# A change to a kernel

A Trainium2 kernel in raw Bass for eight cores. Each change is traced through the code before it is run; then its result is given, and at the end why.

## The inputs

From the reference program:

~~~python
D_MODEL = 1024
BATCH = 2
SEQ = 8192
DEPTH = 2
N_META = 16
CONV_WIDTH = 3
N_HEADS = 16
HEAD_DIM = 64
N_KV_HEADS = 4
Q_PER_KV = N_HEADS // N_KV_HEADS
WINDOW = 128
BLOCK = 128
ROPE_THETA = 10000.0
N_GROUPS = 4
EXPERTS_PER_GROUP = 8
N_EXPERTS = N_GROUPS * EXPERTS_PER_GROUP
TOP_K = 2
D_EXPERT = 256
N_A_LAYERS = DEPTH // 2
N_B_LAYERS = DEPTH - N_A_LAYERS
NORM_EPS = 1e-5
NEG_INF = -1e30
kernel_name = "yoco_shortconv_swa_sink_hier_moe"
def setup_inputs(seed: int = 0) -> dict:
    key = jax.random.key(seed)
    ks = jax.random.split(key, 21)
    D, F, E, G = D_MODEL, D_EXPERT, N_EXPERTS, N_GROUPS
    nrm = lambda k, s, sc: jax.random.normal(k, s, jnp.float32) * sc
    gain = lambda k, s: 1.0 + 0.02 * jax.random.normal(k, s, jnp.float32)
    return {
        "x": nrm(ks[0], (BATCH, SEQ, D), 1.0),
        "meta_tokens": nrm(ks[1], (N_META, D), 1.0),
        "conv_norm_g": gain(ks[2], (N_A_LAYERS, D)),
        "conv_w_in": nrm(ks[3], (N_A_LAYERS, D, 3 * D), D ** -0.5),
        "conv_w": nrm(ks[4], (N_A_LAYERS, CONV_WIDTH, D), CONV_WIDTH ** -0.5),
        "conv_w_out": nrm(ks[5], (N_A_LAYERS, D, D), D ** -0.5),
        "kv_norm_g": gain(ks[6], (D,)),
        "w_kv": nrm(ks[7], (D, 2 * N_KV_HEADS * HEAD_DIM), D ** -0.5),
        "attn_norm_g": gain(ks[8], (N_B_LAYERS, D)),
        "w_q": nrm(ks[9], (N_B_LAYERS, D, N_HEADS * HEAD_DIM), D ** -0.5),
        "w_o": nrm(ks[10], (N_B_LAYERS, N_HEADS * HEAD_DIM, D), (N_HEADS * HEAD_DIM) ** -0.5),
        "sinks": nrm(ks[11], (N_B_LAYERS, N_HEADS), 0.5),
        "ffn_norm_g": gain(ks[12], (DEPTH, D)),
        "router_group_w": nrm(ks[13], (DEPTH, D, G), D ** -0.5),
        "router_group_b": nrm(ks[14], (DEPTH, G), 0.01),
        "router_expert_w": nrm(ks[15], (DEPTH, D, E), D ** -0.5),
        "router_expert_b": nrm(ks[16], (DEPTH, E), 0.01),
        "w_gate": nrm(ks[17], (DEPTH, E, D, F), D ** -0.5),
        "w_up": nrm(ks[18], (DEPTH, E, D, F), D ** -0.5),
        "w_down": nrm(ks[19], (DEPTH, E, F, D), F ** -0.5),
        "final_norm_g": gain(ks[20], (D,)),
    }
~~~

## The kernel

This version passes the check below. Parts that the changes do not touch are left out, as marked.

~~~python
import numpy as np
from contextlib import ExitStack
import concourse.bass as bass
import concourse.mybir as mybir
from concourse.bass_utils import run_bass_kernel_spmd
F32 = mybir.dt.float32
BF16 = mybir.dt.bfloat16
ALU = mybir.AluOpType
AF = mybir.ActivationFunctionType
AX = mybir.AxisListType
D = 1024
NCH = 8
SEQ = 8192
NMETA = 16
HALO = 130
OWN = 2048
TT = HALO + OWN
NKV = TT - 2
NKB = NKV // 128
NE = 32
EPS = 1e-5
TW = 256
SAME_ENGINE_SYNC = True
CAP = 160
OVROWS = 2048
NSLOT = 32 * CAP + 16 * OVROWS
I32 = mybir.dt.int32
U16 = mybir.dt.uint16
def n_overflow(T):
    top = -(-(T - CAP) // 128)
    best = 0
    for k in range(1, 33):
        if k * (CAP + 1) > 2 * T:
            break
        best = max(best, min(k + (2 * T - k * (CAP + 1)) // 128, k * top))
    return best
CST = {}
NCST = 0
for _k, _n in (("base", 32), ("rest", 32), ("delta", 32), ("turn", 32), ("w4", 4), ("w32", 32), ("thr", 16), ("j", 40), ("i32", 32), ("one32", 32),
# ... lines 40 to 45 stand in the diff
L1_TILES = [(HALO + TW * k, TW) for k in range(OWN // TW)]
def tile_idx(t0):
    return 0 if t0 < HALO else 1 + (t0 - HALO) // TW
class Buf:
    __slots__ = ("name", "w", "r")
    def __init__(self, name):
        self.name = name
        self.w = None
        self.r = {}
class Tracker:
    def __init__(self, nc, es, same_engine_sync=True):
        self.nc = nc
        self.eng = {"pe": nc.tensor, "act": nc.scalar, "dve": nc.vector, "pool": nc.gpsimd, "sp": nc.sync}
        self.sem = {k: es.enter_context(nc.semaphore("s_" + k)) for k in ("pe", "act", "dve", "pool")}
        self.tick = {k: 0 for k in self.sem}
        self.waited = {}
        self.dsem = {}
        self.es = es
        self.same = same_engine_sync
        self.nwait = 0
        self.bounds = {}
    def bound(self, n):
        if n not in self.bounds:
            self.bounds[n] = self.nc.gpsimd.to_reg(n)
        return self.bounds[n]
# ... lines 71 to 93 left out
    def op(self, eng, fn, reads=(), writes=()):
        self.deps(eng, reads, writes)
        ins = fn(self.eng[eng])
        self.tick[eng] += 1
        t = self.tick[eng]
        ins.then_inc(self.sem[eng], 1)
        for b in reads:
            b.r[eng] = t
        for b in writes:
            b.w = (eng, t)
            b.r = {}
        return t
    def new_dsem(self, name):
        if name not in self.dsem:
            self.dsem[name] = [self.es.enter_context(self.nc.semaphore("d_" + name)), 0]
    def dma(self, queue, dsem, items):
        self.new_dsem(dsem)
        for (_, _, reads, writes) in items:
            self.deps(queue, reads, writes)
        sem = self.dsem[dsem][0]
        for (o, i, _, _) in items:
            self.eng[queue].dma_start(out=o, in_=i).then_inc(sem, 16)
            self.dsem[dsem][1] += 16
        cnt = self.dsem[dsem][1]
        for (_, _, reads, writes) in items:
            for b in reads:
                b.r[dsem] = cnt
            for b in writes:
                b.w = (dsem, cnt)
                b.r = {}
    def idma(self, dsem, items):
        self.new_dsem(dsem)
        for (_, _, _, _, _, reads, writes) in items:
# ... lines 127 to 135 left out
        for (_, _, _, _, _, reads, writes) in items:
# ... lines 137 to 141 left out
    def barrier(self, skip=()):
        for cons in ("pe", "act", "dve", "pool", "sp"):
# ... lines 144 to 149 left out
    def final_wait(self, dsems):
        for dn in dsems:
            s, cnt = self.dsem[dn]
            self._wait("sp", dn, cnt)
def build_program(debug=None):
    nc = bass.Bass("TRN2", target_bir_lowering=False)
    def din(name, shape, dt=F32):
        return nc.dram_tensor(name, list(shape), dt, kind="ExternalInput").ap()
    xT = din("xT", [D, TT])
    gains_d = din("gains", [128, 6, 8])
    ident_d = din("ident", [128, 128])
    w_in_d = din("w_in", [8, 128, 3 * D])
    cw_d = din("cw", [128, 8, 3])
    w_out_d = din("w_out", [D, D])
    wk_d = din("wk", [128, 2048])
    wv_d = din("wv", [128, 2048])
    wq_d = din("wq", [128, 8192])
    wo_d = din("wo", [128, 8192])
    sinkrow_d = din("sinkrow", [4, 512])
    vsink_d = din("vsink", [128, 128])
    mask_d = din("mask", [128, 256])
    cos_d = din("cos", [128, NKV])
    sin_d = din("sin", [128, NKV])
    kbias_d = din("kbias", [128, NKB])
    wr_d = din("wr", [2, D, 36])
    rb_d = din("rb", [2, 128, 36])
    wcat_d = [din("wcat%d" % l, [NE * 128, 6144]) for l in range(2)]
    cst_d = din("cst", [128, NCST])
# ... lines 178 to 183 stand in the diff
        tr = Tracker(nc, es, same_engine_sync=SAME_ENGINE_SYNC)
        _cnt = [0]
        def sb(stack, name, shape, dt):
            _cnt[0] += 1
            return stack.enter_context(nc.sbuf_tensor("sb%d_%s" % (_cnt[0], name), list(shape), dt))
        h = sb(es, "h", [128, NCH, TT], F32)
        hB = [Buf("h%d" % i) for i in range(9)]
        gains = sb(es, "gains_sb", [128, 6, 8], F32)
        ident = sb(es, "ident_sb", [128, 128], F32)
        onesb = sb(es, "onesb", [128, 128], BF16)
        epsb = sb(es, "epsb", [128, 1], F32)
        cB = Buf("consts")
        ps = es.enter_context(nc.psum_tensor("psb", [128, 4096], F32))
        psum = [ps[:, 512 * i:512 * (i + 1)] for i in range(8)]
        PB = [Buf("ps%d" % i) for i in range(8)]
        def ph(bank, half, n=256, parts=128):
            return psum[bank][0:parts, half * 256: half * 256 + n]
        xT3 = xT.rearrange("(c p) t -> p c t", p=128)
        tr.dma("pool", "xTa", [(h[:, :, 0:HALO], xT3[:, :, 0:HALO], (), hB[0:1])])
        tr.dma("sp", "init", [
            (gains[:], gains_d[:], (), [cB]),
            (ident[:], ident_d[:], (), [cB]),
        ])
        cst = sb(es, "cst_sb", [128, NCST], F32)
        identb = sb(es, "identb", [128, 128], BF16)
        triu = sb(es, "triu", [128, 128], BF16)
        ones1 = sb(es, "ones1", [128, 128], BF16)
        slot = [sb(es, "slot%d" % i, [128, NKB, 2], I32) for i in range(2)]
        slotw = [sb(es, "slotw%d" % i, [128, NKB, 2], F32) for i in range(2)]
        cnt = [sb(es, "cnt%d" % i, [128, 32], F32) for i in range(2)]
        slB = [Buf("slot%d" % i) for i in range(2)]
        cntB = [Buf("cnt%d" % i) for i in range(2)]
        xsB = [Buf("xs%d" % i) for i in range(4)]
        ysB = []
# ... lines 218 to 223 stand in the diff
            return arB[a // 1024:-(-b // 1024)]
        def slotB(p):
            return AR(p * 6144, (p + 1) * 6144)
        flat = arena[:, :, :].rearrange("p a b -> p (a b)")
        o_rx = [sb(es, "o_rx%d" % i, [128, NOV[i]], I32) for i in range(2)]
        o_rw = [sb(es, "o_rw%d" % i, [128, NOV[i]], I32) for i in range(2)]
        ovB = [Buf("ovf%d" % i) for i in range(2)]
        tr.dma("sp", "init", [(cst[:], cst_d[:], (), [cB])])
        def cc(k):
            a, n = CST[k]
            return cst[:, a:a + n]
        c_base, c_rest, c_delta, c_turn, c_w4, c_w32, c_thr, c_j, c_i32, c_one32, c_p = [
            cc(k) for k in ("base", "rest", "delta", "turn", "w4", "w32", "thr", "j", "i32", "one32", "p")]
        tr.op("dve", lambda e: e.tensor_copy(out=identb[:], in_=ident[:]), reads=[cB], writes=[cB])
        tr.op("dve", lambda e: e.tensor_copy(out=triu[:], in_=cc("triu")), reads=[cB], writes=[cB])
        tr.op("dve", lambda e: e.memset(ones1[:], 1.0), writes=[cB])
        tr.op("dve", lambda e: e.memset(onesb[:], 1.0 / D), writes=[cB])
        tr.op("dve", lambda e: e.memset(epsb[:], EPS), writes=[cB])
        def rmsnorm_stages(st, t0, n, gi, out_fn, xnB, scratch):
            sq, sqB, rstd, tB = scratch
            hb = hB[tile_idx(t0)]
            bank = st["ss"]
            def SQ(lo_, hi_):
                for c in range(lo_, hi_):
# ... lines 248 to 250 left out
            def SS(lo_, hi_):
                for c in range(lo_, hi_):
                    k = c % len(sq)
                    tr.op("pe", lambda e: e.matmul(ph(bank, 0, n), lhsT=onesb[:], rhs=sq[k][:, :n],
                                                   start=(c == 0), stop=(c == NCH - 1)),
                          reads=[sqB[k], cB], writes=[PB[bank]])
            def RS():
                tr.op("act", lambda e: e.activation(out=rstd[:, :n], in_=ph(bank, 0, n), func=AF.Ln,
                                                    bias=epsb[:, 0:1], scale=1.0),
                      reads=[cB], writes=[tB, PB[bank]])
                tr.op("act", lambda e: e.activation(out=rstd[:, :n], in_=rstd[:, :n], func=AF.Exp, scale=-0.5),
                      reads=[], writes=[tB])
            def XN():
                for c in range(NCH):
                    tr.op("dve", lambda e: e.scalar_tensor_tensor(out=out_fn(c), in0=h[:, c, t0:t0 + n],
                                                                  scalar=gains[:, gi, c:c + 1], in1=rstd[:, :n],
                                                                  op0=ALU.mult, op1=ALU.mult),
                          reads=[hb, tB, cB], writes=[xnB])
            return [lambda: SQ(0, 4), lambda: SS(0, 4), lambda: SQ(4, 8), lambda: (SS(4, 8), RS()), XN]
        def rmsnorm(st, t0, n, gi, out_fn, xnB, scratch):
            for f_ in rmsnorm_stages(st, t0, n, gi, out_fn, xnB, scratch):
                f_()
        def norm_scratch(stack, k=4):
            sq = [sb(stack, "sq%d" % i, [128, TW], BF16) for i in range(k)]
            sqB = [Buf("sq%d" % i) for i in range(k)]
            rstd = sb(stack, "rstd", [128, TW], F32)
            return (sq, sqB, rstd, Buf("nrm"))
        def wload(dst, src, wbuf):
            return [(dst[:, c, :], src[c * 128:(c + 1) * 128, :], (), [wbuf]) for c in range(NCH)]
        def dump_h():
# ... lines 281 to 290 stand in the diff
                cw = sb(st_, "cw", [128, 8, 3], F32)
                wB = Buf("convw")
                wB2 = Buf("convw2")
                def wcol(j, c, part):
                    a = (c * 3 + part) * 128
                    return arena[:, j // 2, (j % 2) * 3072 + a:(j % 2) * 3072 + a + 128]
                tr.dma("sp", "cwl", [(cw[:], cw_d[:], (), [wB])])
                wjB = [Buf("w_in%d" % j) for j in range(8)]
                for j in range(8):
                    if j == 1:
                        tr.dma("pool", "xTb0", [(h[:, :, HALO:HALO + TW], xT3[:, :, HALO:HALO + TW], (), hB[1:2])])
                    tr.dma("pool", "wA%d" % j, [(arena[:, j // 2, (j % 2) * 3072:(j % 2) * 3072 + 3072], w_in_d[j], (), [wjB[j]])])
                def load_xt(k):
                    tr.dma("pool", "xTb%d" % k, [(h[:, :, HALO + TW * k:HALO + TW * (k + 1)], xT3[:, :, HALO + TW * k:HALO + TW * (k + 1)],
                                                  (), [hB[1 + k]])])
                load_xt(1)
                tr.dma("pool", "wAo", wload(w_out, w_out_d, wB2))
                for k in range(2, OWN // TW):
# ... lines 309 to 314 stand in the diff
                ns = norm_scratch(st_)
                xn = [sb(st_, "xnA%d" % i, [128, NCH, TW], BF16) for i in range(2)]
                xnB = [Buf("xnA%d" % i) for i in range(2)]
                gcs = [sb(st_, "gcs%d" % i, [128, TW], F32) for i in range(2)]
                gcB = [Buf("gcs%d" % i) for i in range(2)]
                u = sb(st_, "u", [128, NCH, TW + 2], F32)
                uB = [Buf("u%d" % j) for j in range(NCH)]
                cv = [sb(st_, "cv_%d" % i, [128, TW], F32) for i in range(4)]
                gbs = [sb(st_, "gbs_%d" % i, [128, TW], F32) for i in range(4)]
                cvB = [Buf("cv_%d" % i) for i in range(4)]
                gbB = [Buf("gbs_%d" % i) for i in range(4)]
                y = [sb(st_, "y%d" % i, [128, NCH, TW], BF16) for i in range(2)]
                yB = [Buf("y%d" % i) for i in range(2)]
                tr.op("dve", lambda e: e.memset(u[:, :, 0:2], 0.0), writes=uB)
                S = dispatch_setup(st_, 0, L0_MOE_TILES, 1)
                psA = {"ss": 6}
                tiles = L0_CONV_TILES
                NT = len(tiles)
                def NORM(ti):
                    t0, n = tiles[ti]
                    return rmsnorm_stages(psA, t0, n, 0, lambda c: xn[ti % 2][:, c, :n], xnB[ti % 2], ns)
                def J_pe(ti, j):
                    t0, n = tiles[ti]
                    p2 = ti % 2
                    bA, bB = 2 * (j % 2), 2 * (j % 2) + 1
                    for part, (bank, half) in enumerate(((bA, 0), (bA, 1), (bB, 0))):
                        for c in range(NCH):
                            tr.op("pe", lambda e: e.matmul(ph(bank, half, n), lhsT=wcol(j, c, part), rhs=xn[p2][:, c, :n],
                                                           start=(c == 0), stop=(c == NCH - 1)),
                                  reads=[wjB[j], xnB[p2]] + AR(3072 * j, 3072 * j + 3072), writes=[PB[bank]])
# ... lines 345 to 377 left out
                def WOUT(ti, jos):
# ... lines 379 to 381 left out
                    for jo in jos:
                        bank = 4 + jo % 2
                        for c in range(NCH):
                            tr.op("pe", lambda e: e.matmul(ph(bank, 0, n), lhsT=w_out[:, c, jo * 128:(jo + 1) * 128],
                                                           rhs=y[p2][:, c, :n], start=(c == 0), stop=(c == NCH - 1)),
                                  reads=[wB2, yB[p2]], writes=[PB[bank]])
                        tr.op("dve", lambda e: e.tensor_tensor(out=h[:, jo, t0:t0 + n], in0=ph(bank, 0, n),
                                                               in1=h[:, jo, t0:t0 + n], op=ALU.add),
                              reads=[hb], writes=[hb, PB[bank]])
# ... lines 391 to 393 left out
                seq = [(ti, j) for ti in range(NT) for j in range(NCH)]
                plan = {}
                for d in range(NT):
                    k0 = 8 * (d + 1)
                    plan.setdefault(k0 + 3, []).append(lambda d=d: WOUT(d, range(0, 4)))
                    plan.setdefault(k0 + 4, []).append(lambda d=d: WOUT(d, range(4, 8)))
                    for i, f_ in enumerate(dispatch(0, d, S, 7, 7)):
                        plan.setdefault(k0 + 5 + i, []).append((i, f_))
                def lagged(k, fn, lag):
                    if 0 <= k - lag < len(seq):
                        fn(*seq[k - lag])
                nst = None
                last = max(plan)
                for k in range(last + 1):
                    if k < len(seq):
                        ti, j = seq[k]
                        if j == 0:
                            nst = NORM(ti + 1) if ti + 1 < NT else None
                        J_pe(ti, j)
                        E1(ti, j)
                    lagged(k, E2, 1)
                    lagged(k, E3, 2)
                    lagged(k, E4, 3)
                    if k < len(seq) and nst is not None and j in slot_:
                        nst[slot_[j]]()
                    todo = plan.get(k, [])
                    for f_ in [f for f in todo if not isinstance(f, tuple)]:
# ... lines 421 to 426 stand in the diff
                overflow_setup(st_, 0, S, u[:].rearrange("p c x -> p (c x)"), uB)
                tr.barrier(skip=WE)
        def dispatch_setup(st_, l, tiles, gi, ns=None, x32=None, nxr=4):
            NB = sum(n // 128 for (_, n) in tiles)
            S = {}
            S["tiles"], S["gi"], S["NB"] = tiles, gi, NB
            S["wr"] = sb(st_, "wr", [128, NCH, 36], F32)
            S["rb"] = sb(st_, "rb", [128, 36], F32)
            S["rB"] = Buf("routerw")
            tr.dma("sp", "wr%d" % l, [
                (S["wr"][:], wr_d[l].rearrange("(c p) f -> p c f", p=128), (), [S["rB"]]),
                (S["rb"][:], rb_d[l], (), [S["rB"]]),
            ])
            S["ns"] = norm_scratch(st_) if ns is None else ns
            S["xn32"], S["xn32B"] = (sb(st_, "xn32", [128, NCH, TW], F32)[:, :, :], Buf("xn32")) if x32 is None else x32
            S["nxr"] = nxr
            S["xnb"] = sb(st_, "xnb", [128, NCH, TW], BF16)
            S["xnbB"] = Buf("xnb")
            S["lgT"] = sb(st_, "lgT", [36, TW], F32)
            S["lgTB"] = Buf("lgT")
            S["xr"] = [sb(st_, "xr%d" % i, [128, D], BF16) for i in range(nxr)]
            S["xrB"] = [Buf("xr%d" % i) for i in range(nxr)]
            for k, w in (("lg", 36), ("gmax", 1), ("gm", 4), ("gsh", 4), ("gsum", 1), ("em", 32), ("sel1", 32),
                         ("sel2", 32), ("v1", 1), ("v2", 1), ("tm", 1), ("dv", 1), ("den", 1), ("val", 32),
                         ("tt", 32), ("pos", 32)):
# ... lines 452 to 458 left out
        def dispatch(l, ti, S, b_ss, b_rt):
# ... lines 460 to 511 left out
            def PICK_group(gl, el):
# ... lines 513 to 515 left out
                A(lambda e: e.activation(out=T("gsh"), in_=T("gsh"), func=AF.Exp))
# ... lines 517 to 533 left out
            def PICK_sum():
                V(lambda e: e.tensor_tensor(out=S["selb"][:, 0:nb, :], in0=T("sel1"), in1=T("sel2"), op=ALU.add))
                V(lambda e: e.tensor_tensor(out=T("dv"), in0=T("v2"), in1=T("v1"), op=ALU.subtract))
                A(lambda e: e.activation(out=T("dv"), in_=T("dv"), func=AF.Exp))
# ... lines 538 to 599 left out
        def overflow_setup(st_, l, S, spare=None, spareB=()):
# ... lines 601 to 645 left out
        def phase_moe(l, tiles, gi, final_gi=None, routed=False):
            with ExitStack() as st_:
# ... lines 648 to 651 left out
                w = [arena[:, i, :] for i in range(NW)]
                wB = [slotB(i) for i in range(NW)]
                wo1 = sb(st_, "wov", [128, 6144], BF16)
                wo = [arena[:, 3, :], wo1[:, :]]
                woB = [slotB(3), [Buf("wov")]]
# ... lines 657 to 665 left out
                if not routed:
                    with ExitStack() as s2:
# ... lines 668 to 672 left out
                        tr.barrier(skip=WE)
                O = {"rx": o_rx[l], "rw": o_rw[l], "B": ovB[l]}
                with ExitStack() as s2:
# ... lines 676 to 694 left out
                    def load_x(e):
                        p = e % 3
                        if e % 4 == 0:
                            g, q = e // 4, (e // 4) % 2
                            tr.dma("sp", "xh%d" % q, [(xh[q][:].bitcast(U16), xs[4096 + g * 128:4096 + (g + 1) * 128, :], xsB, [xhB[q]])])
                        tr.dma("sp", "xg%d" % p, [(xg[p][:].bitcast(U16), xs[e * 128:(e + 1) * 128, :], xsB, [xgB[p]])])
# ... lines 701 to 703 left out
                    def load_wo(j):
                        p = j % 2
                        tr.idma("wo%d" % p, [(wo[p], O["rw"][:, j:j + 1], wcat_d[l][:], False, NE * 128 - 1, [O["B"]], woB[p])])
# ... lines 707 to 712 left out
                    seq = []
                    done = 0
                    for e in range(NE):
                        seq.append(("m", e))
                        want = (e * J + NE - 2) // (NE - 1) if e else 0
                        while done < min(want, J):
                            seq.append(("o", done))
                            done += 1
                    def of(k):
                        kind, i = seq[k]
# ... lines 723 to 739 left out
                    def XT(k):
                        kind, i = seq[k]
# ... lines 742 to 757 left out
                    def GU(k):
                        i, n, w_, wB_, x_, xB_ = of(k)
                        s = k % 2
                        for q in range(4):
                            bank = 2 + q // 2
                            f = q % 2
                            for c in range(NCH):
                                col = (q // 2) * 2048 + c * 256 + f * 128
                                tr.op("pe", lambda e: e.matmul(ps[:, bank * 512 + f * n:bank * 512 + (f + 1) * n],
                                                               lhsT=w_[:, col:col + 128], rhs=x_[:, c, 0:n],
                                                               start=(c == 0), stop=(c == NCH - 1)),
                                      reads=wB_ + [xB_], writes=[PB[bank]])
                        v = lambda bank: ps[:, bank * 512:bank * 512 + 2 * n].rearrange("p (f x) -> p f x", f=2)
# ... lines 771 to 774 left out
                    def DN(k):
                        kind, i = seq[k]
# ... lines 777 to 779 left out
                        for (a, b, bank) in parts:
                            for f in range(2):
                                for half in range(2):
                                    col = 4096 + f * 1024 + half * 512
                                    tr.op("pe", lambda e: e.matmul(ps[0:b - a, (bank + half) * 512:(bank + half + 1) * 512],
                                                                   lhsT=hd[s][:, f, a:b], rhs=w_[:, col:col + 512],
                                                                   start=(f == 0), stop=(f == 1)),
                                          reads=wB_ + [hdB[s]], writes=[PB[bank + half]])
                        y2 = lambda bank, m: ps[0:m, bank * 512:bank * 512 + 1024]
                        p = i % 2
                        if kind == "m":
# ... lines 791 to 793 left out
                            tr.dma("sp", "ym%d" % p, [(ys[i * 128:(i + 1) * 128, :], ym[p][:].bitcast(I32), [ymB[p]], [ynew()])])
                            tr.dma("sp", "yh%d" % p, [(ys[4096 + i * T2:4096 + (i + 1) * T2, :], yh[p][:].bitcast(I32), [yhB[p]],
# ... lines 796 to 805 left out
                    K = len(seq)
# ... lines 807 to 815 left out
                    if l == 0:
                        tr.dma("pool", "wk", [(flat[:, 16384:18432], wk_d[:], (), AR(16384, 18432))])
                        tr.dma("pool", "wv", [(flat[:, 18432:20480], wv_d[:], (), AR(18432, 20480))])
# ... lines 819 to 821 left out
                with ExitStack() as s2:
# ... lines 823 to 827 left out
                    zB = [Buf("z%d" % i) for i in range(2)]
# ... lines 829 to 833 left out
                    def COMBINE(b):
# ... lines 835 to 837 left out
                        tr.op("act", lambda e: e.activation(out=z[q][:], in_=y1[p][:], func=AF.Copy, scale=slotw[l][:, b, 0:1]),
                              reads=[y1B[p], slB[l]], writes=[zB[q]])
                        tr.op("dve", lambda e: e.scalar_tensor_tensor(out=z[q][:], in0=y2[p][:], scalar=slotw[l][:, b, 1:2], in1=z[q][:],
                                                                      op0=ALU.mult, op1=ALU.add),
                              reads=[y2B[p], slB[l]], writes=[zB[q]])
                        for hf in range(2):
                            bank = 2 * q + hf
                            for c4 in range(4):
                                c = hf * 4 + c4
                                tr.op("pe", lambda e: e.transpose(out=ps[:, bank * 512 + c4 * 128:bank * 512 + (c4 + 1) * 128],
                                                                  in_=z[q][:, c * 128:(c + 1) * 128], identity=ident[:]),
                                      reads=[zB[q], cB], writes=[PB[bank]])
                            tr.op("dve", lambda e: e.tensor_tensor(
                                out=h[:, hf * 4:hf * 4 + 4, tb:tb + 128],
                                in0=ps[:, bank * 512:bank * 512 + 512].rearrange("p (c x) -> p c x", c=4),
                                in1=h[:, hf * 4:hf * 4 + 4, tb:tb + 128], op=ALU.add),
                                reads=[hb], writes=[hb, PB[bank]])
                    if final_gi is not None:
# ... lines 856 to 859 left out
                        def FINAL(ti):
# ... lines 861 to 863 left out
                            tr.dma("sp", "out%d" % p2, [(o3[:, :, t0 - HALO:t0 - HALO + n], fob[p2][:, :, :n], [fobB[p2]], ())])
# ... lines 865 to 867 left out
                        if b + 2 < NB:
                            GATHER(b + 2)
                        COMBINE(b)
                        if final_gi is not None and b % 2 == 1 and b >= 3:
                            FINAL((b - 3) // 2)
                    if final_gi is not None:
                        FINAL(len(tiles) - 1)
                        tr.final_wait(["out0", "out1"])
                    tr.barrier()
        def phase_stream():
            with ExitStack() as st_:
                tiles = L0_MOE_TILES
                NT = len(tiles)
                R = 6
                wq3 = flat[:, 0:8192].rearrange("p (c d) -> p c d", c=NCH)
                wo3 = flat[:, 8192:16384].rearrange("p (c d) -> p c d", c=NCH)
                wk3 = flat[:, 16384:18432].rearrange("p (c d) -> p c d", c=NCH)
                wv3 = flat[:, 18432:20480].rearrange("p (c d) -> p c d", c=NCH)
                wqB, woB_, wkB, wvB = AR(0, 8192), AR(8192, 16384), AR(16384, 18432), AR(18432, 20480)
                x32 = flat[:, 20480:24576].bitcast(F32).rearrange("p (c x) -> p c x", c=NCH)
                x32B = Buf("x32")
                y1 = [sb(st_, "y1_%d" % i, [128, D], F32) for i in range(2)]
                y2 = [sb(st_, "y2_%d" % i, [128, D], F32) for i in range(2)]
                y1B = [Buf("y1_%d" % i) for i in range(2)]
                y2B = [Buf("y2_%d" % i) for i in range(2)]
# ... lines 893 to 899 stand in the diff
                blks = [t0 + b0 for (t0, n) in tiles for b0 in range(0, n, 128)]
                b_of = [sum(n // 128 for (_, n) in tiles[:ti]) for ti in range(NT)]
                NB = len(blks)
                def GATHER(b):
                    if b >= NB:
                        return
                    p = b % 2
                    tr.idma("ya%d" % p, [(y1[p][:].bitcast(I32), slot[0][:, b, 0:1], ys[:], False, NSLOT - 1, ysB + [slB[0]], [y1B[p]])])
                    tr.idma("yb%d" % p, [(y2[p][:].bitcast(I32), slot[0][:, b, 1:2], ys[:], False, NSLOT - 1, ysB + [slB[0]], [y2B[p]])])
                def load_cs(ti):
                    if ti >= NT:
                        return
                    t0, n = tiles[ti]
# ... lines 913 to 920 stand in the diff
                load_cs(1)
                tr.dma("pool", "tab", [(vsink[:], vsink_d[:], (), [tabB]), (mask[:], mask_d[:], (), [tabB])])
                tr.dma("pool", "wq", [(flat[:, 4096 * i:4096 * i + 4096], wq_d[:, 4096 * i:4096 * i + 4096], (), AR(4096 * i, 4096 * i + 4096))
                                      for i in range(2)])
# ... lines 925 to 936 stand in the diff
                KB_ = [Buf("K%d" % i) for i in range(R)]
                VB_ = [Buf("V%d" % i) for i in range(R)]
                ns = norm_scratch(st_, NCH)
                xk = sb(st_, "xk", [128, NCH, TW], BF16)
                xq = sb(st_, "xq", [128, NCH, TW], BF16)
                xkB, xqB = Buf("xk"), Buf("xq")
                rt_ = [sb(st_, "rp%d" % i, [128, TW], F32) for i in range(4)]
                rtB = [Buf("rp%d" % i) for i in range(4)]
                QA = [sb(st_, "QA%d" % i, [128, 4, TW], BF16) for i in range(2)]
                QB = [sb(st_, "QB%d" % i, [128, 4, TW], BF16) for i in range(2)]
                QB_ = [Buf("Q%d" % i) for i in range(2)]
                OT = [sb(st_, "OT%d" % i, [128, NCH, TW], BF16) for i in range(2)]
                OB = [Buf("OT%d" % i) for i in range(2)]
                PT = [sb(st_, "PT%d" % i, [128, 1024], BF16) for i in range(2)]
                PTB = [Buf("PT%d" % i) for i in range(2)]
                rden = sb(st_, "rden", [64, 512], F32)
                rdB = Buf("rden")
                S = dispatch_setup(st_, 1, L1_TILES, 4, ns=ns, x32=(x32, x32B), nxr=3)
                ring = lambda kb: (kb + 1) % R
                def ZMIX(b):
                    p = b % 2
                    tr.op("act", lambda e: e.activation(out=y1[p][:], in_=y1[p][:], func=AF.Copy, scale=slotw[0][:, b, 0:1]),
                          reads=[slB[0]], writes=[y1B[p]])
                    tr.op("dve", lambda e: e.scalar_tensor_tensor(out=y1[p][:], in0=y2[p][:], scalar=slotw[0][:, b, 1:2], in1=y1[p][:],
                                                                  op0=ALU.mult, op1=ALU.add),
                          reads=[y2B[p], slB[0]], writes=[y1B[p]])
                def ZADD(b, hf):
# ... lines 964 to 966 left out
                    for c4 in range(4):
                        c = hf * 4 + c4
# ... lines 969 to 971 left out
                    tr.op("dve", lambda e: e.tensor_tensor(
                        out=h[:, hf * 4:hf * 4 + 4, tb:tb + 128], in0=psum[6][:, :].rearrange("p (c x) -> p c x", c=4),
                        in1=h[:, hf * 4:hf * 4 + 4, tb:tb + 128], op=ALU.add),
                        reads=[hb], writes=[hb, PB[6]])
                    if hf == 1:
                        GATHER(b + 2)
                def norms(ti):
# ... lines 979 to 981 left out
                    def XH(hf):
                        cs_ = slice(hf * 4, hf * 4 + 4)
# ... lines 984 to 986 left out
                        for gi, dst, dB in ((2, xk, xkB), (3, xq, xqB)):
                            if gi == 3 and ti == 0:
                                continue
                            for c in range(hf * 4, hf * 4 + 4):
# ... lines 991 to 1019 left out
                def VPROJ(ti):
                    t0, n = tiles[ti]
                    for b in range(n // 128):
                        kb = (t0 - 2) // 128 + b
                        r = ring(kb)
                        for c in range(NCH):
                            tr.op("pe", lambda e: e.matmul(ph(4, b, 256), lhsT=xk[:, c, 128 * b:128 * b + 128], rhs=wv3[:, c, :],
                                                           start=(c == 0), stop=(c == NCH - 1)),
                                  reads=wvB + [xkB], writes=[PB[4]])
                        tr.op("act", lambda e: e.activation(out=Vx[:, r, :, 0:64], in_=ph(4, b, 256).rearrange("p (g d) -> p g d", g=4),
                                                            func=AF.Copy, scale=kvalid[:, kb:kb + 1]),
                              reads=[tabB], writes=[VB_[r], PB[4]])
                        tr.op("act", lambda e: e.activation(out=Vx[:, r, :, 64:128], func=AF.Copy, scale=kvalid[:, kb:kb + 1],
                                                            in_=ones1[:, 0:64].unsqueeze(1).to_broadcast([128, 4, 64])),
                              reads=[tabB, cB], writes=[VB_[r]])
# ... lines 1035 to 1041 left out
                def SC(ti, ui):
                    t0, n = tiles[ti]
                    q, qb, g = ti % 2, ui // 4, ui % 4
                    gs = slice(32 * g, 32 * g + 32)
                    cur = (t0 - 2) // 128 + qb
                    for kbi, kb in enumerate((cur - 1, cur)):
                        r = ring(kb)
                        o = psum[kbi][:, :].rearrange("p (i x) -> p i x", i=4)
                        for K_, Q_ in ((KA, QA), (KB, QB)):
                            tr.op("pe", lambda e: e.matmul(o, lhsT=K_[gs, r * 128:r * 128 + 128], rhs=Q_[q][gs, :, 128 * qb:128 * qb + 128],
                                                           start=(K_ is KA), stop=False),
                                  reads=[KB_[r], QB_[q]], writes=[PB[kbi]])
                        tr.op("pe", lambda e: e.matmul(o, lhsT=identb[:], stop=True, start=False,
                                                       rhs=mask[:, kbi * 128:kbi * 128 + 128].unsqueeze(1).to_broadcast([128, 4, 128])),
                              reads=[tabB, cB], writes=[PB[kbi]])
                    tr.op("act", lambda e: e.activation(out=PT[ui % 2][:], in_=ps[:, 0:1024], func=AF.Exp, scale=0.125),
                          reads=[], writes=[PTB[ui % 2], PB[0], PB[1]])
                def PV(ti, ui):
                    t0, n = tiles[ti]
                    qb, g = ui // 4, ui % 4
                    cur = (t0 - 2) // 128 + qb
                    bank = 2 + ui % 2
                    for kbi, kb in enumerate((cur - 1, cur)):
                        r = ring(kb)
                        tr.op("pe", lambda e: e.matmul(psum[bank][:, :], lhsT=Vx[:, r, g, :], rhs=PT[ui % 2][:, kbi * 512:kbi * 512 + 512],
                                                       start=(kbi == 0), stop=False),
# ... lines 1068 to 1074 stand in the diff
                          reads=[], writes=[rdB])
                    for half in range(2):
                        tr.op("dve", lambda e: e.tensor_tensor(
                            out=OT[ti % 2][64 * half:64 * half + 64, 2 * g:2 * g + 2, 128 * qb:128 * qb + 128],
                            in0=psum[bank][0:64, half * 256:(half + 1) * 256].rearrange("p (a b) -> p a b", a=2),
                            in1=rden[:, half * 256:(half + 1) * 256].rearrange("p (a b) -> p a b", a=2), op=ALU.mult),
                            reads=[rdB], writes=[OB[ti % 2], PB[bank]])
                def OPROJ(ti, jo):
                    t0, n = tiles[ti]
                    hb = hB[tile_idx(t0)]
                    half = jo % 2
                    for c in range(NCH):
                        tr.op("pe", lambda e: e.matmul(ph(5, half, n), lhsT=wo3[:, c, jo * 128:(jo + 1) * 128], rhs=OT[ti % 2][:, c, :n],
                                                       start=(c == 0), stop=(c == NCH - 1)),
                              reads=woB_ + [OB[ti % 2]], writes=[PB[5]])
                    tr.op("dve", lambda e: e.tensor_tensor(out=h[:, jo, t0:t0 + n], in0=ph(5, half, n), in1=h[:, jo, t0:t0 + n], op=ALU.add),
                          reads=[hb], writes=[hb, PB[5]])
                plan = {}
                def at(k, pr, fn):
# ... lines 1094 to 1100 stand in the diff
                        at(k0 + 2 * b + 1, 4, lambda bb=bb: ZADD(bb, 0))
                        at(k0 + 2 * b + 2, 3.9, lambda bb=bb: ZADD(bb, 1))
# ... lines 1103 to 1109 stand in the diff
                        at(k0 + 10 + i, 2, lambda ti=ti, i=i: QPROJ(ti, i))
                    for ui in range(8):
                        at(k0 + 15 + ui, 0, lambda ti=ti, ui=ui: SC(ti, ui))
                        at(k0 + 16 + ui, 1, lambda ti=ti, ui=ui: PV(ti, ui))
                    for jo in range(NCH):
                        at(k0 + 24 + jo, 3, lambda ti=ti, jo=jo: OPROJ(ti, jo))
                    if ti == NT - 1:
                        at(k0 + 32, 9, lambda: [load_w(1, e) for e in range(3)])
                    for i, f_ in enumerate(dispatch(1, ti - 1, S, 7, 7)):
                        at(k0 + 32 + i, 6, f_)
# ... lines 1120 to 1125 stand in the diff
            with ExitStack() as st_:
                ns = norm_scratch(st_)
                ob = [sb(st_, "ob%d" % i, [128, NCH, TW], F32) for i in range(2)]
                obB = [Buf("ob%d" % i) for i in range(2)]
                psE = {"ss": 3}
                o3 = outT.rearrange("(c p) t -> p c t", p=128)
                for ti, (t0, n) in enumerate(L1_TILES):
                    p2 = ti % 2
                    rmsnorm(psE, t0, n, 5, lambda c: ob[p2][:, c, :n], obB[p2], ns)
                    tr.dma("sp", "out%d" % p2, [(o3[:, :, t0 - HALO:t0 - HALO + n], ob[p2][:, :, :n], [obB[p2]], ())])
                tr.final_wait(["out0", "out1"])
        stages = [("init", lambda: None), ("conv", phase_conv), ("moe0", lambda: phase_moe(0, L0_MOE_TILES, 1, routed=True)), ("stream", phase_stream),
                  ("moe1", lambda: phase_moe(1, L1_TILES, 4, final_gi=(None if debug else 5), routed=True))]
        done = False
        for name, fn in stages:
            fn()
            if debug == name:
                dump_h()
                done = True
                break
        if not done:
            if debug:
                phase_final()
                dump_h()
        else:
            with ExitStack() as st_:
                z = sb(st_, "zz", [128, NCH, TW], F32)
                zB = Buf("zz")
                tr.op("dve", lambda e: e.memset(z[:], 0.0), writes=[zB])
                o3 = outT.rearrange("(c p) t -> p c t", p=128)
                tr.dma("sp", "outz", [(o3[:, :, k * TW:(k + 1) * TW], z[:], [zB], ()) for k in range(OWN // TW)])
# ... lines 1157 to 1165 left out
def prep_shared(inp):
# ... lines 1167 to 1177 left out
    half = lambda hf: np.concatenate([g * 64 + hf * 32 + np.arange(32) for g in range(4)])
    S["wk"] = lay(wk[:, np.concatenate([half(0), half(1)])])
    S["wv"] = lay(wv)
    qa = np.concatenate([np.concatenate([(4 * g + i) * 64 + hf * 32 + np.arange(32) for g in range(4)])
                         for i in range(4) for hf in range(2)])
# ... lines 1183 to 1257 left out
~~~

## The check

Each version is built for the chip and then run in the instruction-level simulator with its race detector on. The run must end, and the outputs must be finite and agree with the reference within bounds. A version can fail by a data race, a semaphore race, a deadlock, NaN or inf, wrong values, a read of memory that it has not written, or a refusal by the build. The simulator fills memory that was never written with NaN and refuses most reads of bytes that still belong to an earlier tile.

## Change 1, to the kernel above

~~~diff
--- before.py
+++ after.py
@@ -40,6 +40,7 @@
                ("p", 1), ("triu", 128)):
     CST[_k] = (NCST, _n)
     NCST += _n
+STAGED = [e for e in range(32) if e % 3 != 2]
 NOV = [n_overflow(TT - 2), n_overflow(OWN)]
 L0_CONV_TILES = [(0, 130)] + [(HALO + TW * k, TW) for k in range(OWN // TW)]
 L0_MOE_TILES = [(2, 128)] + [(HALO + TW * k, TW) for k in range(OWN // TW)]
@@ -178,6 +179,7 @@
     outT = nc.dram_tensor("outT", [D, OWN], F32, kind="ExternalOutput").ap()
     xs = nc.dram_tensor("xs", [NSLOT, D], U16).ap()
     ys = nc.dram_tensor("ys", [NSLOT, D], I32).ap()
+    wst = nc.dram_tensor("wst", [len(STAGED) * 128, 6144], BF16).ap()
     if debug:
         dbg_h = nc.dram_tensor("dbg_h", [D, TT], F32, kind="ExternalOutput").ap()
     with ExitStack() as es:
@@ -218,6 +220,8 @@
         def ynew():
             ysB.append(Buf("ys%d" % len(ysB)))
             return ysB[-1]
+        esrow = sb(es, "esrow", [128, 512], BF16)
+        esB = Buf("esrow")
         arena = sb(es, "arena", [128, 4, 6144], BF16)
         arB = [Buf("arena%d" % i) for i in range(24)]
         def AR(a, b):
@@ -281,10 +285,25 @@
             tr.barrier()
             tr.dma("sp", "dbg", [(dbg_h.rearrange("(c p) t -> p c t", p=128), h[:, :, :], hB, ())])
             tr.final_wait(["dbg"])
+        wstB = [Buf("wst%d" % i) for i in range(2 * len(STAGED))]
+        def stage(l, i):
+            k, hf = i // 2, i % 2
+            e = STAGED[k]
+            tr.dma("pool", "st%d" % (i % 4), [(wst[k * 128:(k + 1) * 128, hf * 3072:(hf + 1) * 3072],
+                                               wcat_d[l][e * 128:(e + 1) * 128, hf * 3072:(hf + 1) * 3072], (), [wstB[i]])])
+        def stage_upto(l, n):
+            while staged[l] < min(n, 2 * len(STAGED)):
+                stage(l, staged[l])
+                staged[l] += 1
+        staged = [0, 0]
         def load_w(l, e):
             p = e % 3
+            if e in STAGED:
+                k = STAGED.index(e)
+                tr.dma("sp", "wb%d" % p, [(arena[:, p, :], wst[k * 128:(k + 1) * 128, :], wstB[2 * k:2 * k + 2], slotB(p))])
+                return
             tr.dma("pool", "we%d" % p, [(arena[:, p, :], wcat_d[l][e * 128:(e + 1) * 128, :], (), slotB(p))])
-        WE = ("we0", "we1", "we2")
+        WE = ("wb0", "wb1", "we2")
         def phase_conv():
             with ExitStack() as st_:
                 w_out = sb(st_, "w_out", [128, NCH, D], BF16)
@@ -309,6 +328,11 @@
                     load_xt(k)
                 zrow = sb(st_, "zrow", [128, D], BF16)
                 zB = Buf("zrow")
+                es32 = zrow[:, :].bitcast(F32)
+                tr.dma("sp", "sink", [(es32[32 * g:32 * g + 1, :], sinkrow_d[g:g + 1, :], (), [zB]) for g in range(4)])
+                for g in range(4):
+                    tr.op("act", lambda e: e.activation(out=esrow[32 * g:32 * g + 1, :], in_=es32[32 * g:32 * g + 1, :], func=AF.Exp),
+                          reads=[zB], writes=[esB])
                 tr.op("dve", lambda e: e.memset(zrow[:], 0.0), writes=[zB])
                 tr.dma("pool", "zero", [(xs[0:32 * CAP, :].rearrange("(a p) d -> p a d", p=128),
                                        zrow[:].bitcast(U16).unsqueeze(1).to_broadcast([128, 32 * CAP // 128, D]), [zB], xsB)])
@@ -421,6 +445,8 @@
                         f_()
                     for _, f_ in sorted([f for f in todo if isinstance(f, tuple)], key=lambda f: -f[0]):
                         f_()
+                    if k < len(seq) and k >= 10:
+                        stage_upto(0, (k - 9) * 44 // 60)
                     if k == len(seq) - 1:
                         for e in range(3):
                             load_w(0, e)
@@ -893,7 +919,6 @@
                 cs = [sb(st_, "cs%d" % i, [128, 2, TW], BF16) for i in range(2)]
                 csB = [Buf("cs%d" % i) for i in range(2)]
                 kvalid = sb(st_, "kvalid", [128, NKB], F32)
-                esrow = sb(st_, "esrow", [128, 512], BF16)
                 vsink = sb(st_, "vsink", [128, 128], BF16)
                 mask = sb(st_, "mask", [128, 256], BF16)
                 tabB = Buf("tables")
@@ -913,8 +938,6 @@
                     p = ti % 2
                     tr.dma("pool", "cs%d" % p, [(cs[p][:, 0, :n], cos_d[:, t0 - 2:t0 - 2 + n], (), [csB[p]]),
                                                 (cs[p][:, 1, :n], sin_d[:, t0 - 2:t0 - 2 + n], (), [csB[p]])])
-                e32B = Buf("esrow32")
-                es32 = sb(st_, "es32", [128, 128], F32)
                 GATHER(0)
                 GATHER(1)
                 load_cs(0)
@@ -925,12 +948,6 @@
                 tr.dma("pool", "wo", [(flat[:, 8192 + 4096 * i:12288 + 4096 * i], wo_d[:, 4096 * i:4096 * i + 4096], (),
                                        AR(8192 + 4096 * i, 12288 + 4096 * i)) for i in range(2)])
                 tr.dma("sp", "tab2", [(kvalid[:], kbias_d[:], (), [tabB])])
-                for i in range(4):
-                    tr.dma("sp", "tab3", [(es32[32 * g:32 * g + 1, :], sinkrow_d[g:g + 1, 128 * i:128 * i + 128], (), [e32B])
-                                          for g in range(4)])
-                    for g in range(4):
-                        tr.op("act", lambda e: e.activation(out=esrow[32 * g:32 * g + 1, 128 * i:128 * i + 128],
-                                                            in_=es32[32 * g:32 * g + 1, :], func=AF.Exp), reads=[e32B], writes=[tabB])
                 KA = sb(st_, "KA", [128, R * 128], BF16)
                 KB = sb(st_, "KB", [128, R * 128], BF16)
                 Vx = sb(st_, "Vx", [128, R, 4, 128], BF16)
@@ -1068,7 +1085,7 @@
                               reads=[VB_[r], PTB[ui % 2]], writes=[PB[bank]])
                     tr.op("pe", lambda e: e.matmul(psum[bank][:, :], lhsT=vsink[32 * g:32 * g + 1, :], rhs=esrow[32 * g:32 * g + 1, :],
                                                    start=False, stop=True),
-                          reads=[tabB], writes=[PB[bank]])
+                          reads=[tabB, esB], writes=[PB[bank]])
                     tr.op("act", lambda e: e.activation(out=rden[:, :], in_=psum[bank][64:128, :], func=AF.Ln),
                           reads=[], writes=[rdB, PB[bank]])
                     tr.op("act", lambda e: e.activation(out=rden[:, :], in_=rden[:, :], func=AF.Exp, scale=-1.0),
@@ -1094,7 +1111,7 @@
                     plan.setdefault(k, []).append((pr, len(plan.get(k, [])), fn))
                 P = 8
                 for ti in range(NT):
-                    k0 = P * ti
+                    k0 = P * ti - (4 if ti else 0)
                     for b in range(tiles[ti][1] // 128):
                         bb = b_of[ti] + b
                         at(k0 + 2 * b, 4, lambda bb=bb: ZMIX(bb))
@@ -1103,7 +1120,7 @@
                     for i, f_ in enumerate(norms(ti)):
                         at(k0 + 5 + i, 5, f_)
                     at(k0 + 9, 2, lambda ti=ti: KPROJ(ti))
-                    at(k0 + 14, 2, lambda ti=ti: VPROJ(ti))
+                    at(k0 + (14 if ti else 10), 2, lambda ti=ti: VPROJ(ti))
                     if ti == 0:
                         continue
                     for i in range(4):
@@ -1120,6 +1137,8 @@
                 for k in range(max(plan) + 1):
                     for _, _, f_ in sorted(plan.get(k, []), key=lambda f: f[:2]):
                         f_()
+                    if k >= 6:
+                        stage_upto(1, (k - 5) * 44 // 80)
                 overflow_setup(st_, 1, S, xk[:].rearrange("p c x -> p (c x)").bitcast(F32), [xkB])
                 tr.barrier(skip=WE)
         def phase_final():
~~~

### Trace

1. Hunks in order.
 - `STAGED`: experts with `e % 3 != 2`.
 - `wst`: DRAM scratch, `len(STAGED)*128` rows by 6144 bf16.
 - `esrow` moves to the outer stack with its own `esB`.
 - `stage`, `stage_upto`, `staged`: halves of an expert go from `wcat_d` to `wst` on the pool queue, semaphores `st0`..`st3`, buffers `wstB[i]`.
 - `load_w`: staged experts come from `wst` on sp, semaphore `wb%d`; `WE` becomes `wb0, wb1, we2`.
 - Conv phase: sink rows go into `zrow` viewed as fp32, four Exp into `esrow`, then the zero memset.
 - Conv loop: `stage_upto(0, ...)` from k = 10.
 - Stream: old `esrow`, `es32`, `tab3` go; the sink matmul reads `esB`.
 - Stream plan: `k0` is 4 less for ti > 0, VPROJ(0) moves from 14 to 10, `stage_upto(1, ...)` from k = 6.

2. Sizes. Of 0..31, residue 2 has 2, 5, ..., 29: ten experts. So 22 are staged, in 44 halves, which agrees with the constant 44. `wst` has 2816 rows; k = 21 uses rows 2688..2815. Columns are 0:3072 and 3072:6144. All are inside.

3. Load names. Is `WE` right? Expert 0 uses `wb0`, expert 1 `wb1`, expert 2 `we2`. Since p = e % 3, slot 2 is always unstaged and slots 0 and 1 always staged, so no slot alternates between semaphores. The fp32 to bf16 cast stays on pool, where the Trainium skill's page on DMA requires it; sp copies bf16 to bf16, which HWDGE may do. This closes.

4. Sink rows. `zrow` is 1024 bf16, so the fp32 view is 512 wide and equals a `sinkrow_d` row. Four DMAs on `sink` are issued in one `tr.dma` call, and `zB` records their total of 64. The Exp instructions read `zB`, write partitions 0, 32, 64, 96 and record `esB`. The memset writes `zB`, so its dependencies include the act reads. The matmul reads exactly `esrow[32*g:32*g+1,:]` and names `esB`. All 512 columns are written before the first read. No other allocation ends up on `esrow`, as it lives in `es`. In the stream phase 512 B per partition are saved; the other phases gain 1024 B and their totals cannot be formed from the printed lines.

5. Staging rate in conv. NT is 9, so `seq` has 72 entries. At k = 10, (1)*44//60 = 0; at k = 11, 88//60 = 1, so half 0 is issued. At k = 40, 31*44//60 = 22. At k = 71, 62*44//60 = 45, clipped to 44. The call precedes `load_w(0, e)` at k = 71, so every half read is already issued in program order. The tracker therefore knows the writers.

6. Which increments meet the wait? `stage` uses `"st%d" % (i % 4)`. Halves 0, 4, 8, ..., 40 all increment `st0`: eleven DMAs, end value 176. `dma` does only `deps(queue, reads, writes)` before issue, then `.then_inc(sem, 16)` and `b.w = (dsem, cnt)`. In layer 0 each `wstB[i]` is a fresh buffer with w None and r empty, and the reads are `()`. So there is nothing for half 4 to depend on, and nothing waits for half 0 before half 4 is issued on the same semaphore.

7. Does anything else separate them? Pool issues dispatch DMAs in between, but their buffers are not `wstB`. The barrier comes after the conv loop. Queue order does not help: the Trainium skill's DMA page says nothing orders DMAs across the 16 engines, and that two in flight sharing a semaphore let a later DMA's early completions fill the count; it asks for one semaphore per in-flight slot. Lines 71 to 93, with `deps` and `_wait`, are left out; the recorded pair is (semaphore, count).

8. The consumer. At k = 71 `load_w(0, 0)` reads `wstB[0:2]`, whose writers are (`st0`, 16) and (`st1`, 16). The sp queue must wait for `st0` at 16 while all eleven `st0` DMAs have been issued with up to 176 increments pending. That 16 can be made of increments of halves 0, 4, 8 and others. `load_w(0, 1)` does the same with `st2` and `st3` at 16. This precedes `tr.barrier(skip=WE)`, which would only later cover the full counts. The wait neither names one DMA nor proves that `wst` rows 0..127 have landed. The data read behind it is equally unproven, but the ambiguous wait comes first.

9. Are the older semaphores used so? `init` is used twice, but the second call writes `cB`, whose writer is (`init`, 32), so it waits. `xg%d` writes `xgB[p]`, guarded likewise. `wA%d` and `xTb%d` have separate names. `ym%d` reads `ymB[p]`, which must be refilled after the earlier store read it. In these printed cases a previous use is waited for, or a group is waited for at its total. The `st` group lacks that guard.

10. Layer 1. The `wstB[i]` writers now hold layer 0 counts, at most 176, already reached at a barrier. `stage(1, i)` also depends on the `wb` reads, complete by the barrier after moe0. That protects the DRAM rows, but again not one `st0` DMA from the next. Issue is complete at k = 85 (80*44//80 = 44), before `load_w(1, e)` at 60 + 32 = 92. The first load waits for `st0` and for `st1` at 192 out of 352, for `st1` with the same ambiguity.

11. The moved schedule. Tile 1 now has k0 = 4: ZMIX(1) at 4, ZADD(1) at 5 and 6, ZADD(2) at 7 and 8, norms(1) from 9. GATHER(1) is issued before the loop, GATHER(2) at k = 2, GATHER(3) at k = 6. Norms(0) starts at 5 and KPROJ(0) stays at 9; VPROJ(0) at 10 follows it. Does norms(1) overwrite `xk` before VPROJ(0)? Its first stage is at 9, and XH is a later stage, whose exact index is left out. Whether bank 6 of ZADD meets an open sum of norms(0) also rests on omitted lines. For ti ≥ 1 all relative distances are unchanged: K and V of tile 1 at 13 and 18, SC from 19. No failure is shown here.

12. Weighing. Sizes, `esrow` and slot names close. The first fault met is at the end of conv, where sp waits for 16 on `st0` though several unordered DMAs can supply it. It follows from the issue structure on every schedule, even if half 0 usually lands long before. The remaining doubt is whether the omitted wait code or the detector treats a pool queue as ordered. A semaphore race is forecast.

Verdict before the run: it fails with a semaphore race (chance of passing: 23 in 100).

### Result

The version failed with a semaphore race.

~~~text
SemaphoreRace: SP (I-5441) waits for semaphore $127 d_st0 >= 16, which can be met by Pool (I-781) (incremented it to 16) and also by Pool (I-1583) (incremented it to 48): on hardware the wait may pass after either.
~~~

## Trying a fix

Steps 6 and 8 found it: SP (I-5441) waits for `d_st0` at 16, half 0's count (Pool I-781), while unordered half 8 (Pool I-1583, count 48) can supply it. Each reuse must follow its slot's previous completion; a slot buffer written by `stage` supplies this in both layers.

~~~diff
--- before.py
+++ after.py
@@ -287,9 +287,10 @@
             tr.final_wait(["dbg"])
         wstB = [Buf("wst%d" % i) for i in range(2 * len(STAGED))]
+        stqB = [Buf("stq%d" % i) for i in range(4)]
         def stage(l, i):
             k, hf = i // 2, i % 2
             e = STAGED[k]
             tr.dma("pool", "st%d" % (i % 4), [(wst[k * 128:(k + 1) * 128, hf * 3072:(hf + 1) * 3072],
-                                               wcat_d[l][e * 128:(e + 1) * 128, hf * 3072:(hf + 1) * 3072], (), [wstB[i]])])
+                                               wcat_d[l][e * 128:(e + 1) * 128, hf * 3072:(hf + 1) * 3072], (), [wstB[i], stqB[i % 4]])])
         def stage_upto(l, n):
             while staged[l] < min(n, 2 * len(STAGED)):
~~~

Pool now waits for half i - 4 before issuing half i, so increments past 16 are ordered after those the SP wait counted. Layer 1 continues at 192 with the same guard. No semaphore or SBUF byte is added, and Pool waits only for issued DMAs, so no cycle appears. The remaining risk is a hidden fault in the shifted stream schedule, chiefly `ZADD` in bank 6 beside `norms(0)`, whose lines are partly left out. Chance of passing: 77 in 100.

The patched version passed the check.

The run confirms that the guard in `stage` closes the race, and nothing else failed in the simulator; the patched version was not run on a chip. The patch cures the fault in both layers. It gives up having more than one half in flight per `st` semaphore, so at most four in all, and the wait also holds later Pool work. "Each reuse must follow" names one cure: a semaphore per half would also separate the counts.

## Why change 1 failed

The deciding rule: where DMAs each add 16 to one semaphore, an increment that a wait did not count is harmless only if it is ordered after that wait, or after the increments the wait counted. It comes from the check's race detector; the Trainium skill's DMA page supports it, since two DMAs in flight on one semaphore can fill a wait early. A chip could thus read stale `wst` rows; not run. Before the change, `load_w` wrote `slotB(p)`, which ordered successive loads on `we%d`.

The trace in hindsight. The real cause was found. Steps 6 to 8 decided it.

Step 11 rested on left-out norm stages; the patched version passed with its schedule unchanged, so the doubt about bank 6 did not show as a failure. Step 7 lacked the printed `deps`; the result settles that pool order was not counted as completion.

To carry over. When a change rotates many DMAs over a few semaphores, check for each wait that every increment which it does not count is ordered after the wait or after the increments that it counts. A buffer keyed like the semaphore, written by each DMA beside its own destination, is one way to get that order.
